# A change to a kernel

A Trainium2 kernel in Tile. Each change is traced through the code before it is run; then its result is given, and at the end why.

## The inputs

From the reference program:

~~~python
D_MODEL = 1024
BATCH = 1
SEQ = 256
DEPTH = 1
DN_HEADS = 8
DN_HEAD_DIM = 128
DN_WIDTH = DN_HEADS * DN_HEAD_DIM
DN_CONV = 5
CHUNK = 64
SC_WIDTH = D_MODEL
SC_CONV = 3
N_BRANCH = 2
IN_SIZES = (3 * DN_WIDTH, DN_WIDTH, 2 * DN_HEADS, 2 * DN_HEADS, 3 * SC_WIDTH, N_BRANCH * D_MODEL)
IN_WIDTH = sum(IN_SIZES)
N_EXPERTS = 32
TOP_K = 4
D_FF = D_MODEL
SWIGLU_LIMIT = 7.0
SWIGLU_ALPHA = 1.702
MOE_BLOCK = 256
EPS = 1e-6
kernel_name = "hybrid_gdn_shortconv_moe_adaln_encoder"
_drawn_inputs = setup_inputs
def setup_inputs(seed: int = 0) -> dict:
    key = jax.random.key(seed)
    ks = jax.random.split(key, 24)
    nrm = lambda k, shape, s: jax.random.normal(k, shape, jnp.float32) * s
    dt = jnp.exp(jax.random.uniform(ks[6], (DEPTH, 2, DN_HEADS), jnp.float32,
                                    math.log(1e-3), math.log(1e-1)))
    return {
        "x": nrm(ks[0], (BATCH, SEQ, D_MODEL), 1.0),
        "c": nrm(ks[1], (BATCH, D_MODEL), 1.0),
        "ada_w": nrm(ks[2], (DEPTH, D_MODEL, 6 * D_MODEL), 0.5 * D_MODEL ** -0.5),
        "ada_b": nrm(ks[3], (DEPTH, 6 * D_MODEL), 0.02),
        "norm1_w": 1.0 + nrm(ks[4], (DEPTH, D_MODEL), 0.02),
        "w_in": nrm(ks[5], (DEPTH, D_MODEL, IN_WIDTH), D_MODEL ** -0.5),
        "conv_qkv_w": nrm(ks[7], (DEPTH, DN_CONV, 3 * DN_WIDTH), DN_CONV ** -0.5),
        "a_log": jnp.log(jax.random.uniform(ks[8], (DEPTH, 2, DN_HEADS), jnp.float32, 1.0, 16.0)),
        "dt_bias": dt + jnp.log(-jnp.expm1(-dt)),
        "onorm_w": 1.0 + nrm(ks[9], (DEPTH, DN_HEAD_DIM), 0.02),
        "w_up_a": nrm(ks[10], (DEPTH, DN_WIDTH, D_MODEL), DN_WIDTH ** -0.5),
        "conv_sc_w": nrm(ks[11], (DEPTH, SC_CONV, SC_WIDTH), SC_CONV ** -0.5),
        "w_out_sc": nrm(ks[12], (DEPTH, SC_WIDTH, D_MODEL), SC_WIDTH ** -0.5),
        "w_o": nrm(ks[13], (DEPTH, D_MODEL, D_MODEL), D_MODEL ** -0.5),
        "norm2_w": 1.0 + nrm(ks[14], (DEPTH, D_MODEL), 0.02),
        "router_w": nrm(ks[15], (DEPTH, D_MODEL, N_EXPERTS), D_MODEL ** -0.5),
        "router_b": nrm(ks[16], (DEPTH, N_EXPERTS), 0.01),
        "moe_w1": nrm(ks[17], (DEPTH, N_EXPERTS, D_MODEL, 2 * D_FF), D_MODEL ** -0.5),
        "moe_b1": nrm(ks[18], (DEPTH, N_EXPERTS, 2 * D_FF), 0.01),
        "moe_w2": nrm(ks[19], (DEPTH, N_EXPERTS, D_FF, D_MODEL), D_FF ** -0.5),
        "moe_b2": nrm(ks[20], (DEPTH, N_EXPERTS, D_MODEL), 0.01),
        "final_norm_w": 1.0 + nrm(ks[21], (D_MODEL,), 0.02),
    }
def setup_inputs(seed=0):
    import zlib
    import numpy as np
    out = dict(_drawn_inputs(seed))
    spreads = {}
    factors = {'norm1_w': 4.619,
     'onorm_w': 63.264,
     'norm2_w': 80.808,
     'router_b': 156.96,
     'moe_b1': 200.0,
     'moe_b2': 200.0,
     'final_norm_w': 21.367}
    for name, (base, spread) in spreads.items():
        noise = np.random.default_rng([zlib.crc32(name.encode()), seed]).standard_normal(out[name].shape)
        drawn = base * np.exp(spread * noise) if base else spread * noise
        out[name] = __import__('jax').numpy.asarray(drawn.astype(out[name].dtype))
    for name, factor in factors.items():
        out[name] = (out[name] * factor).astype(out[name].dtype)
    return out
~~~

## The kernel

This version passes the check below. Parts that the changes do not touch are left out, as marked.

~~~python
from contextlib import ExitStack
from itertools import cycle, zip_longest
import concourse.bass as bass
import concourse.tile as tile
from concourse import mybir
from concourse.bass import ds
from concourse._compat import with_exitstack
from concourse.masks import make_identity
FT = mybir.dt.float32
FR = mybir.dt.float32r
BF = mybir.dt.bfloat16
I32 = mybir.dt.int32
AF = mybir.ActivationFunctionType
OP = mybir.AluOpType
PSUM = bass.MemoryType.PSUM
DRAM = bass.MemoryType.DRAM
T = 256
D = 1024
KT = D // 128
H = 8
NE = 32
# ... lines 22 to 25 left out
NQ = 8
QS = 256
GROUPS = ((2, 2, 2, 2), (3, 1, 2, 2))
FF = 1024
# ... lines 30 to 39 left out
    return bass.AP(tensor=ap.tensor, offset=ap.offset, ap=[[width, n], [1, width]])
def bcast_rows(ap, n, parts=128):
    return bass.AP(tensor=ap.tensor, offset=ap.offset, ap=[[0, parts], [1, n]])
@with_exitstack
def encoder_block(ctx, tc, x, c, ada_w, ada_b, norm1_w, w_in, conv_qkv_w, a_log, dt_bias, onorm_w,
# ... lines 45 to 47 left out
    V, A, G, PE = nc.vector, nc.scalar, nc.gpsimd, nc.tensor
# ... lines 49 to 51 left out
    consts = ctx.enter_context(tc.tile_pool(name="consts", bufs=1))
    dram = ctx.enter_context(tc.tile_pool(name="dram", bufs=1, space=DRAM))
    ident = consts.tile([128, 128], FT, name="ident")
    make_identity(nc, ident)
    ecol = consts.tile([128, 2], FT, name="ecol")
# ... lines 57 to 59 left out
    one_f = consts.tile([128, 128], FT, name="one_f")
# ... lines 61 to 69 left out
    pin = tc.keep_in_program_order
    def rsqrt(dst, src):
        n = src.shape[1]
        G.tensor_tensor(dst, src, half_m.to_broadcast([128, n]), op=OP.pow)
    xv = x[0].rearrange("(t p) d -> p t d", p=128)
    col1 = consts.tile([128, 89], FT, name="col1")
    col2 = consts.tile([128, 120], FT, name="col2")
    mod = consts.tile([128, 48], FT, name="mod")
# ... lines 78 to 83 left out
    keep = ctx.enter_context(tc.tile_pool(name="keep", bufs=1, side="right"))
    pm = ctx.enter_context(tc.tile_pool(name="pm", bufs=1, space=PSUM))
    def bank(tag, bufs, n=512):
        return pm.tile([128, n], FT, name=tag, tag=tag, bufs=bufs)
    accs = cycle(("mm", "dd", "dd", "mm", "mm", "dd"))
    def misc(n=512):
        return pm.tile([128, n], FT, name="misc", tag="pt", bufs=2)
    def acc():
        return pm.tile([128, 512], FT, name="acc", tag=next(accs), bufs=3)
    def w1_bias(pa, bsel, b1c, pss, parts=(0, 1, 2, 3), first=False, pinned=False):
        for c in parts:
            b = 32 * c
            i = PE.matmul(pss[c], bsel[b:b + 32, pa * 128:(pa + 1) * 128], b1c[b:b + 32], start=first, stop=not first,
                          tile_position=(b, 0), skip_group_check=True)
            if pinned:
                tc.keep_in_program_order(i)
# ... lines 100 to 103 left out
        return wk.tile(shape, dt, name=name, tag="hx", bufs=2)
    with ExitStack() as mix:
        late = mix.enter_context(tc.tile_pool(name="late", bufs=1))
        stream = mix.enter_context(tc.tile_pool(name="stream", bufs=1))
        early = ExitStack()
        ep = early.enter_context(tc.tile_pool(name="early", bufs=1, side="right"))
# ... lines 110 to 157 left out
        raw_pool, pinned, raw_more, raw_n = [(ep, 6)], [], [], [0]
        def load_raw(src, col, n, half=None):
# ... lines 160 to 178 left out
        def ada_mm(j):
            w = load_raw(ada_w, j * 256, 256)
            ps = bank("pt", 2)
            for k in range(KT):
                g = (k % 4) * 32
                PE.matmul(ps[g:g + 32, 0:256], crep[:, k, 0:32], w[:, k, :], start=k < 4, stop=k >= 4,
                          tile_position=(0, g), skip_group_check=True)
# ... lines 186 to 213 left out
        def split(job, behind=False):
            if job.parts:
                return
            src = job.cut(job.load())
# ... lines 218 to 251 left out
        def chunk(src, col, n=256):
# ... lines 253 to 263 left out
        def proj(src, col, act, post, lo="vv"):
            ld, box = chunk(src, col), []
            def mm(i):
                def f(wh, wl):
                    if i == 0:
                        box.append(bank("mm", 3))
                    three_pass(box[0][:, i * T:(i + 1) * T], wh, wl, *act())
                return f
# ... lines 272 to 274 left out
        def early_mm(j, parts, tiles, behind=False):
# ... lines 276 to 293 left out
        for j in range(4):
# ... lines 295 to 317 left out
            ks = slice(2 * j, 2 * j + 2)
# ... lines 319 to 326 left out
            for i in range(2):
                wh, wl = (ep.tile([128, 2, 512], FR, name=n, tag=n, bufs=4) for n in ("wh", "wl"))
                src = w[:, :, i * 512:(i + 1) * 512]
# ... lines 330 to 341 left out
        tmp = mix.enter_context(tc.tile_pool(name="dtmp", bufs=8))
# ... lines 343 to 360 left out
            def f():
                for w in what:
                    fetched[w] = fetch(*w)
# ... lines 364 to 416 left out
        dp = ctx.enter_context(tc.tile_pool(name="delta", bufs=1, side="right"))
# ... lines 418 to 469 left out
        def conv_silu(ps, tile0, dst):
            acc = t2("cacc")
            th = t2("cth2")
# ... lines 473 to 511 left out
        def delta2(hp):
            hs = slice(2 * hp, 2 * hp + 2)
            pv = pv_ps.pop(hp)
            rk = rqk[:, 1, hs]
# ... lines 516 to 567 left out
            def f():
                for b in range(b0, b1):
                    n = 31 - b
                    V.tensor_tensor(X1[:, 0:n, 0:b + 1], X2[:, b + 1:32, b:b + 1].to_broadcast([128, n, b + 1]),
                                    E[:, b:b + 1, 0:b + 1].to_broadcast([128, n, b + 1]), op=OP.mult)
                    V.tensor_tensor(E[:, b + 1:32, 0:b + 1], E[:, b + 1:32, 0:b + 1], X1[:, 0:n, 0:b + 1],
                                    op=OP.subtract)
# ... lines 575 to 591 left out
            def f():
                for g in gs:
                    py = bank("dd", 3)
                    m0 = d * 16 + g * 4
                    for j in range(4):
                        PE.matmul(py[:, j * 128:(j + 1) * 128], ed[d][:, g * 4 + j, :], LTf[:, m0 + j, :],
                                  start=True, stop=True)
                    V.tensor_tensor(LTf[:, m0:m0 + 4], py.rearrange("p (m n) -> p m n", m=4), mask_b[d], op=OP.mult)
# ... lines 600 to 670 left out
            def f():
                p = bank("dd", 3)
                for j in range(4):
                    h = 4 * g + j
                    for d in range(2):
                        PE.matmul(p[:, j * 128:(j + 1) * 128], AT[d][:, h, cc], uA[:, d, h, cc],
                                  start=d == 0, stop=d == 1)
                V.tensor_tensor(qs_[:, 4 * g:4 * g + 4, cc], p.rearrange("p (h n) -> p h n", h=4),
                                qs_[:, 4 * g:4 * g + 4, cc], op=OP.add)
                junk = tmp.tile([128, 128], FT, name="junk", tag="junk", bufs=1)
                for j in range(4):
                    h = 4 * g + j
                    A.activation(junk, qs_[:, h, cc], AF.Square, accum_out=osq[:, h, cc:cc + 1])
            return f
        def o_scale(g):
            def f():
                hs = slice(4 * g, 4 * g + 4)
                V.tensor_scalar(fq[:, hs], rqk[:, 0, hs], 128.0 ** -0.5, None, op0=OP.mult)
                V.tensor_tensor(osq[:, hs], osq[:, hs], fq[:, hs], op=OP.mult)
                V.tensor_tensor(osq[:, hs], osq[:, hs], fq[:, hs], op=OP.mult)
                V.tensor_scalar(osq[:, hs], osq[:, hs], 1.0 / 128, EPS, op0=OP.mult, op1=OP.add)
                rsqrt(fl(orr[:, hs]), fl(osq[:, hs]))
                V.tensor_tensor(orr[:, hs], orr[:, hs], fq[:, hs], op=OP.mult)
                for h in range(4 * g, 4 * g + 4):
                    for cc in range(2):
                        if ("aa", "aa")[g][cc] == "a":
                            A.activation(qs_[:, h, cc], qs_[:, h, cc], AF.Copy, scale=orr[:, h, cc:cc + 1])
                        else:
                            V.tensor_scalar(qs_[:, h, cc], qs_[:, h, cc], orr[:, h, cc:cc + 1], None, op0=OP.mult)
# ... lines 700 to 706 left out
            def f():
                sz = fetch("siz_d", hp)
                p = bank("dd", 3)
                for i, cc, o in four:
                    PE.transpose(p[:, o:o + 128], qs_[:, 2 * hp + i, cc], ident)
                ot = t2("ot")
                hs = slice(2 * hp, 2 * hp + 2)
                V.scalar_tensor_tensor(ot, pair(p), onw, sz, op0=OP.mult, op1=OP.mult)
                A.copy(oh_box[0][:, hs], ot)
                V.tensor_tensor(oh_box[1][:, hs], ot, oh_box[0][:, hs].bitcast(FT), op=OP.subtract)
            return f
        yb_box, sb2_box, gbs = [], [], {}
        def yb_alloc():
            raw_more.clear()
            yb_box.append(late.tile([128, KT, T], FR, name="ybh", tag="a8c"))
            yb_box.append(late.tile([128, KT, T], FR, name="ybl", tag="a8d"))
# ... lines 723 to 728 left out
        def ui_jobs(i):
            def post(ps):
                cg = cgs[i]
                V.tensor_tensor(cg, pair(ps), cg, op=OP.mult)
                acc = t2("sacc")
# ... lines 734 to 742 left out
        def bg_jobs(i):
            def post(ps):
                acc = cgs.pop(i)
# ... lines 746 to 774 left out
        def ada_half(lot, q, kh):
# ... lines 776 to 778 left out
            c0 = 2048 + (4 * lot + q) * 512
# ... lines 780 to 812 left out
        def router_load():
            rbox.append(stream.tile([128, KT, 36], FT, name="rw", tag="crep")[:, :, 0:NE])
            rbox.append(consts.tile([128, NE], FT, name="rb"))
            rbox.append(consts.tile([128, 2, 4], FT, name="ssp"))
# ... lines 817 to 819 left out
        def w_half():
# ... lines 821 to 824 left out
            if i == NHALF - 2:
                pair_box.append(wp_box[0].tile([128, 2, 2, 2, 512], FT, name="wst", tag="pair", bufs=1))
# ... lines 827 to 829 left out
        def w1_tile(p, k, m, regs):
            w = w_half()
            src = (moe_w1[0, 2 * p + m:2 * p + m + 1] if p < 2 else moe_w1[0, ds(regs[2 * (p % 2) + m], 1)])
# ... lines 833 to 860 left out
        def load_x1():
            s_box.append(late.tile([128, KT, T], FR, name="sh", tag="a8c"))
            s_box.append(late.tile([128, KT, T], FR, name="sl", tag="a8d"))
            x1_box.append(keep.tile([128, 2, D], FT, name="x1", tag="x1"))
# ... lines 865 to 868 left out
        def route_t(i, ts=(0, 1)):
            def f():
                x1 = x1_box[0]
                if ts[0] == 0:
                    xTs.append(tmp.tile([128, 2, 2, 128], FT, name="xT", tag="t4"))
                xT, n = xTs[i], len(ts)
                p = bank("dd", 3)[:, 0:n * 256].rearrange("p (t k n) -> p t k n", t=n, k=2)
                for j, t in enumerate(ts):
                    for kk in range(2):
                        m = PE.transpose(p[:, j, kk], x1[:, t, (2 * i + kk) * 128:(2 * i + kk + 1) * 128], ident)
                        if n == 1:
                            pin(m)
                if n == 2:
                    A.copy(xT, p)
                else:
                    (V.tensor_copy if "av"[ts[0]] == "v" else A.copy)(xT[:, ts[0]], p[:, 0])
            return f
        def route_m(i, ts=(0, 1)):
            def f():
                if i == 0:
                    pl_box.extend([bank("pt", 2), bank("pt", 2)])
                for t in ts:
                    for kk in range(2):
                        k = 2 * i + kk
                        m = PE.matmul(pl_box[t][:, 0:NE], xTs[i][:, t, kk], rbox[0][:, k],
                                      start=k == 0, stop=k == KT - 1)
                        if i == 3:
                            pin(m)
            return f
# ... lines 898 to 906 left out
        def wo_jobs(i):
            ld, box = chunk(w_o, i * 256), []
            def mm(kh):
                def f(wh, wl):
                    if kh == 0:
                        box.extend([bank("mm", 3), bank("mm", 3)])
                    sh, sl = s_box
                    for t in range(2):
                        o = box[t][:, 0:256]
                        tk = slice(t * 128, (t + 1) * 128)
                        for k4 in range(4):
                            k = 4 * kh + k4
                            PE.matmul(o, sh[:, k, tk], wh[:, k4], start=k == 0, stop=False)
                            PE.matmul(o, sh[:, k, tk], wl[:, k4], start=False, stop=False)
                            PE.matmul(o, sl[:, k, tk], wh[:, k4], start=False, stop=k == KT - 1)
                return f
            def post():
                cs = slice(i * 256, (i + 1) * 256)
                x1 = x1_box[0]
                dx = t2("dx")
                for t in range(2):
                    V.tensor_tensor(dx[:, t], box[t][:, 0:256], gtm_box[0][:, cs], op=OP.mult)
                    V.tensor_tensor(x1[:, t, cs], x1[:, t, cs], dx[:, t], op=OP.add)
                for t in range(2):
                    A.activation(dx[:, t], x1[:, t, cs], AF.Square, accum_out=rbox[2][:, t, i:i + 1])
            return [Job(ld, lambda w, kh=kh: w[:, 4 * kh:4 * kh + 4, :], mm(kh), post if kh else None)
# ... lines 933 to 935 left out
        def nada(n=1):
            return [op for _, op in zip(range(n), ada)]
# ... lines 938 to 947 left out
        nx = lambda it, n: [j for _, j in zip(range(n), it)]
# ... lines 949 to 957 left out
        for i, st in enumerate(steps):
# ... lines 959 to 967 left out
        em.add(list(ada), [o_sum(g, cc) for g in range(2) for cc in range(2)], lambda: prefetch(2), sb2_alloc, router_load, mod_rows)
# ... lines 969 to 973 left out
        for i in range(4):
            if i < 3:
                late_items.append(ahead(*[("sb_d", i + 1)] * (gbe > i + 1), ("siz_d", i + 1)))
            else:
                late_items.append(ahead(("ta_d", 0), ("ta_d", 1)))
# ... lines 979 to 982 left out
        for i in range(3):
            late_items += [wos[i + 1][0], route_t(i), wos[i + 1][1]] + [route_m(i)] * (i < 2)
# ... lines 985 to 991 left out
        for i, it in enumerate(tail):
# ... lines 993 to 997 left out
        def sum_squares():
            V.tensor_reduce(ss2, rbox[2][:, :, 0:3], axis=mybir.AxisListType.X, op=OP.add)
            V.tensor_scalar(ss2, ss2, 1.0 / D, EPS, op0=OP.mult, op1=OP.add)
        ss2 = consts.tile([128, 2], FT, name="ss2")
        def bias_load():
            b1c = dp.tile([128, 512], FT, name="b1c", tag="m2")
            for b in range(4):
                pin(nc.sync.dma_start(b1c[32 * b:32 * b + 32], moe_b1[0][:, 512 * b:512 * b + 512]))
            bsel = tri_ul
            off = 0
            for m, g in enumerate(GROUPS[0]):
                V.tensor_scalar(bsel[:, off:off + 32 * g], ecol[:, 0:1].to_broadcast([128, 32 * g]), float(m), None,
                                op0=OP.is_equal)
                off += 32 * g
            rbox.extend([b1c, bsel])
        pss0, bias_parts = [], []
        def bias0(n, pinned=True):
            if not pss0:
                pss0.extend(acc() for _ in range(4))
# ... lines 1017 to 1025 stand in the diff
        ssp, cbr = rbox[2], rbox[1]
        pin(V.scalar_tensor_tensor(ss2, ssp[:, :, 3], 1.0 / D, ss2, op0=OP.mult, op1=OP.add))
        rs2 = consts.tile([128, 2], FT, name="rs2")
        rsqrt(rs2, ss2)
        lg = consts.tile([128, 2, NE + 4], FT, name="lg")
        V.memset(lg[:, :, NE:NE + 4], -3.0e38)
        for t in range(2):
            pin(V.scalar_tensor_tensor(lg[:, t, 0:NE], pl_box[t][:, 0:NE], rs2[:, t:t + 1], cbr,
                                       op0=OP.mult, op1=OP.add))
    x1 = x1_box[0]
    tap("x1", x1)
    work = ctx.enter_context(tc.tile_pool(name="work", bufs=1))
    moe = ctx.enter_context(tc.tile_pool(name="moe", bufs=1))
    h2h = moe.tile([128, 2, D], FR, name="h2h")
    h2l = moe.tile([128, 2, D], FR, name="h2l")
    def norm_cols(cs):
        for t in range(2):
            A.activation(h2h[:, t, cs], x1[:, t, cs], AF.Copy, scale=rs2[:, t:t + 1])
        for t in range(2):
            pin(V.scalar_tensor_tensor(h2l[:, t, cs], x1[:, t, cs], rs2[:, t:t + 1], h2h[:, t, cs].bitcast(FT),
# ... lines 1046 to 1054 left out
    G.affine_select(out=tri_s, in_=one_f, pattern=[[1, 128]], compare_op=OP.is_gt, fill=0.0,
                    base=0, channel_multiplier=-1)
    tgt = moe.tile([128, NQ, 4], FT, name="tgt")
    G.iota(tgt[:, 0], pattern=[[1, 4]], base=-4, **io)
    for m, (st, b0) in enumerate(((1, 0), (-1, 27), (-1, 13), (1, 14))):
        G.iota(tgt[:, 1:, m], pattern=[[st, NQ - 1]], base=b0, **io)
    erow = moe.tile([128, NE], FT, name="erow")
    G.iota(erow, pattern=[[1, NE]], base=0, **io)
# ... lines 1063 to 1069 stand in the diff
    pidx_i = moe.tile([1, NE], I32, name="pidx_i")
    nov = moe.tile([1, NE + 1], I32, name="nov")
    sel4 = moe.tile([128, 2, 4, NE], FT, name="sel4")
    mr = moe.tile([128, 2, NE + 4], FT, name="mr")
# ... lines 1074 to 1076 left out
    gat = moe.tile([128, 2, 4, NE], FT, name="gat")
    rk = moe.tile([128, 2, NE], FT, name="rk")
    cnt = moe.tile([128, 1], FT, name="cnt")
    key = moe.tile([128, 3], FT, name="key")
    keyr = moe.tile([128, NE], FT, name="keyr")
    def members(q):
        off = 0
        for m, g in enumerate(GROUPS[min(q, 1)]):
            yield 4 * q + m, off, 32 * g
            off += 32 * g
    def bias_rows(q):
        bsel = work.tile([128, QS], FT, name="bsel", tag="bsel", bufs=1)
        for cpos, off, n in members(q):
            V.tensor_copy(bsel[:, off:off + n], perm[:, cpos:cpos + 1].to_broadcast([128, n]))
        return bsel
    prk = misc()
    mx = [moe.tile([128, 8], FT, name=f"mx{t}") for t in range(2)]
    for t in range(2):
        pin(V.max(mx[t], lg[:, t]))
    for t in range(2):
        pin(V.memset(mx[t][:, TOPK:8], -3.0e38))
        pin(V.match_replace(out=mr[:, t], in_to_replace=mx[t], in_values=lg[:, t], imm_value=-3.3e38))
    sel = sel4[:, :, 0]
    pin(V.tensor_tensor(sel, mr[:, :, 0:NE], lg[:, :, 0:NE], op=OP.not_equal))
    tap("lg", lg)
# ... lines 1102 to 1108 stand in the diff
    def spare(tag, cols=512):
        return work.tile([128, cols], FT, name="wst", tag=tag, bufs=2 if tag in ("g", "ysb", "aT") else 1)
    e4 = dp.tile([128, 1024], FT, name="wst", tag="e4")
    for k, m, ts in ((KT - 2, 0, [fw, spare("pg"), spare("pgT")]), (KT - 2, 1, [spare("aT", 1024), spare("aT", 1024)]),
                     (KT - 1, 0, [spare("g"), spare("g"), spare("u"), spare("th")]),
                     (KT - 1, 1, [spare("ysb"), spare("ysb"), e4])):
        c, qs = 0, []
        for t in ts:
            n = t.shape[1]
            nc.sync.dma_start(t, moe_w1[0, m, k * 128:(k + 1) * 128, c:c + n])
# ... lines 1119 to 1126 stand in the diff
            for t in range(2):
                pin(V.tensor_tensor(P[:, t].rearrange("p (m s) -> p m s", m=4),
                                    iota[:, None, 0:64].to_broadcast([128, 4, 64]),
                                    rk[:, t, 0:4, None].to_broadcast([128, 4, 64]), op=OP.is_equal))
            return P
        for t in range(2):
            for cpos, off, n in members(q):
                V.tensor_scalar(P[:, t, off:off + n], iota[:, 0:n], rks[:, 0, t, cpos:cpos + 1], None, op0=OP.is_equal)
        return P
    def gather_part(P, xq, ks):
        p = misc()
        for kk, k in enumerate(ks):
            o = p[:, kk * QS:(kk + 1) * QS]
# ... lines 1140 to 1165 stand in the diff
            for cpos, off, n in members(q):
                V.tensor_scalar(pg[:, t, off:off + n], iota[:, 0:n], rks[:, 0, t, cpos:cpos + 1],
                                rks[:, 1, t, cpos:cpos + 1], op0=OP.is_equal, op1=OP.mult)
# ... lines 1169 to 1175 stand in the diff
    def owners(q):
        return [m for m, g in enumerate(GROUPS[min(q, 1)]) for _ in range(g)]
    def swiglu(n, g_ps, u_ps):
        g = work.tile([128, 512], FT, name="g", tag="g", bufs=2)
        u = work.tile([128, 512], FT, name="u", tag="u", bufs=1)
        th = work.tile([128, 512], FT, name="th", tag="th", bufs=1)
        V.tensor_scalar(g[:n], g_ps[:n], 7.0, None, op0=OP.min)
        A.activation(th[:n], g[:n], AF.Tanh, scale=0.851)
        V.tensor_scalar(u[:n], u_ps[:n], 7.0, -7.0, op0=OP.min, op1=OP.max)
        V.scalar_tensor_tensor(g[:n], u[:n], 1.0, g[:n], op0=OP.add, op1=OP.mult)
        V.scalar_tensor_tensor(g[:n], th[:n], 1.0, g[:n], op0=OP.add, op1=OP.mult)
        return g
# ... lines 1188 to 1226 stand in the diff
        return moe_w2[0, 2 * p + m:2 * p + m + 1] if p < 2 else moe_w2[0, ds(regs[2 * (p % 2) + m], 1)]
    def scaled(ps, c0, n):
        y = work.tile([128, 512], FT, name="ysb", tag="ysb", bufs=2)[:, 0:n]
        V.tensor_tensor(y, ps[:, 0:n], gtf_box[0][:, c0:c0 + n], op=OP.mult)
        return y
    def w2_pair(p, aT, gt, regs, mids={}):
        q, pa = divmod(p, 2)
        own = owners(q)[4 * pa:4 * pa + 4]
        ys = [acc() for _ in range(2)]
        for c in range(4):
            w = []
            for m in range(2):
                t = w_half()
                nc.sync.dma_start(t, w2_rows(p, m, regs)[:, 256 * c:256 * c + 256].rearrange("e (p i) n -> p (e i n)", i=2))
                w.append(t.rearrange("p (i n) -> p i n", i=2))
            for i in range(2):
# ... lines 1243 to 1257 stand in the diff
        c0, n = parts[0][0], sum(n for _, n in parts)
        ys = [acc() for _ in parts]
        nc_ = 2048 // (2 * n)
        for c1 in range(0, 4, nc_):
            w = []
            for m in range(2):
                t = w_half()[:, 0:nc_ * 2 * n].rearrange("p (c i n) -> p c i n", c=nc_, i=2)
                src = w2_rows(p, m, regs)
                for c in range(nc_):
                    nc.sync.dma_start(t[:, c], src[:, 256 * (c1 + c):256 * (c1 + c) + 256, c0:c0 + n]
                                      .rearrange("e (p i) n -> p (e i) n", i=2))
                w.append(t)
            for c in range(nc_):
                for i in range(2):
# ... lines 1272 to 1295 stand in the diff
        V.scalar_tensor_tensor(key[:, 0:1], cnt, 32.0, ecol[:, 0:1], op0=OP.mult, op1=OP.subtract)
        V.scalar_tensor_tensor(keyr, p[:, 0:NE], 32.0, erow, op0=OP.mult, op1=OP.subtract)
        V.tensor_scalar(keyr, keyr, key[:, 0:1], None, op0=OP.is_gt)
        V.tensor_reduce(key[:, 1:2], keyr[:, 4:NE], axis=mybir.AxisListType.X, op=OP.add)
        V.tensor_tensor(key[:, 1:2], key[:, 1:2], ecol[:, 1:2], op=OP.mult)
        V.tensor_scalar(key[:, 2:3], ecol[:, 0:1], 4.0, 0.0, op0=OP.subtract, op1=OP.min)
        V.tensor_tensor(key[:, 1:2], key[:, 1:2], key[:, 2:3], op=OP.add)
        V.tensor_scalar(perm, tgt.rearrange("p q m -> p (q m)"), key[:, 1:2], None, op0=OP.is_equal)
# ... lines 1304 to 1306 left out
            V.scalar_tensor_tensor(ex[:, t], ex[:, t], 1.0, sel[:, t], op0=OP.mult, op1=OP.mult,
                                   accum_out=den[:, t:t + 1])
        V.reciprocal(den, den)
        for t in range(2):
# ... lines 1311 to 1330 stand in the diff
        no = work.tile([128, NE, 8], FT, name="no", tag="u", bufs=1)[0:1]
        V.tensor_tensor(no, ex1[:, :, None].to_broadcast([1, NE, 8]), j32[:, None, :].to_broadcast([1, NE, 8]), op=OP.is_gt)
        nof = moe.tile([1, NE + 1], FT, name="nof")
# ... lines 1334 to 1361 stand in the diff
        c0, n = PARTS[i]
        xv = x1[:, t, c0:c0 + n]
        o = ssf[:, t, i:i + 1]
        junk = work.tile([128, 512], FT, name="junk", tag="th" if eng == "a" else "u", bufs=1)[:, 0:n]
        if eng == "a":
            A.activation(junk, xv, AF.Square, accum_out=o)
        else:
            V.scalar_tensor_tensor(junk, xv, 1.0, xv, op0=OP.mult, op1=OP.mult, accum_out=o)
    def finish_part(xf, i, engs="aa"):
        cs = slice(PARTS[i][0], PARTS[i][0] + PARTS[i][1])
        for t in range(2):
# ... lines 1373 to 1430 stand in the diff
        with tc.For_i(0, NE, 1) as cp:
            pq, gq, ohe = ov[:, 0:2], ov[:, 2:4], ov[:, 4:5]
            V.tensor_copy(pq, rks[:, 0, :, ds(cp, 1)].rearrange("p t e -> p (t e)"))
            V.tensor_copy(gq, rks[:, 1, :, ds(cp, 1)].rearrange("p t e -> p (t e)"))
            V.tensor_copy(ohe, perm[:, ds(cp, 1)])
            e = nc.values_load(pidx_i[0:1, ds(cp, 1)], min_val=0, max_val=NE - 1)
            nb = nc.values_load(nov[0:1, ds(cp, 1)], min_val=0, max_val=8)
            with tc.For_i(0, nb, 1) as b:
# ... lines 1439 to 1445 left out
                p = misc()
                for k in range(KT):
                    n = 0
                    for t in range(2):
                        for hx in (h2h, h2l):
                            PE.matmul(p[:, k * 32:(k + 1) * 32], hx[:, t, k * 128:(k + 1) * 128].bitcast(FT),
                                      Po[:, t], start=n == 0, stop=n == 3, skip_group_check=True)
                            n += 1
                    A.activation(xo[:, k], p[:, k * 32:(k + 1) * 32], AF.Identity, scale=afc[:, k:k + 1],
                                 bias=mod[:, 24 + k:25 + k])
                gto = ov[0:32, 512:768].rearrange("p (t n) -> p t n", t=2)
                p = misc()
                for t in range(2):
                    PE.transpose(p[0:32, t * 128:(t + 1) * 128], Pg[:, t], ident)
                A.copy(gto, p[0:32, 0:T].rearrange("p (t n) -> p t n", t=2))
                aTo = ov[:, 768:1024].rearrange("p (k n) -> p k n", n=32)
                for half in range(2):
                    pss = [acc() for _ in range(2)]
                    for gu in range(2):
                        bs = slice(32 * (2 * gu + half), 32 * (2 * gu + half) + 32)
                        PE.matmul(pss[gu][0:32], ohe[bs].to_broadcast([NE, 32]), b1c[bs],
                                  start=True, stop=False, tile_position=(bs.start, 0), skip_group_check=True)
                    for k in range(KT):
                        wo = wp_box[0].tile([128, 2, 2, 512], FT, name="wst", tag="wst")[:, 0]
                        for gu in range(2):
                            c0 = gu * FF + half * 512
                            nc.sync.dma_start(wo[:, gu], moe_w1[0, ds(e, 1), k * 128:(k + 1) * 128, c0:c0 + 512]
                                              .rearrange("e p n -> p (e n)"))
                        for gu in range(2):
                            PE.matmul(pss[gu][0:32], xo[:, k], wo[:, gu], start=False, stop=k == KT - 1,
                                      skip_group_check=True)
                    act_t(32, swiglu(32, *pss), aTo[:, half * 4:half * 4 + 4, :])
                for half in range(2):
                    y = acc()
                    for f in range(KT):
                        wo = wp_box[0].tile([128, 2, 2, 512], FT, name="wst", tag="wst")[:, 0]
                        nc.sync.dma_start(wo[:, 0], moe_w2[0, ds(e, 1), f * 128:(f + 1) * 128,
                                                           half * 512:(half + 1) * 512]
                                          .rearrange("e p n -> p (e n)"))
                        PE.matmul(y[0:32], aTo[:, f], wo[:, 0], start=f == 0, stop=f == KT - 1,
                                  skip_group_check=True)
                    yo = work.tile([128, 512], FT, name="ysb", tag="ysb", bufs=2)[0:32]
                    V.tensor_tensor(yo, y[0:32], gtf_box[0][0:32, half * 512:(half + 1) * 512], op=OP.mult)
                    combine([gto], [yo], half * 512, 512)
        for i in range(len(PARTS) - 1):
            finish_part(xf, i)
    finish_part(xf, len(PARTS) - 1, "av")
    ss3 = moe.tile([128, 2], FT, name="ss3")
    rs3 = moe.tile([128, 2], FT, name="rs3")
    V.tensor_reduce(ss3, ssf, axis=mybir.AxisListType.X, op=OP.add)
    V.tensor_scalar(ss3, ss3, 1.0 / D, EPS, op0=OP.mult, op1=OP.add)
# ... lines 1497 to 1503 left out
_INS = ['x', 'c', 'ada_w', 'ada_b', 'norm1_w', 'w_in', 'conv_qkv_w', 'a_log', 'dt_bias', 'onorm_w', 'w_up_a',
        'conv_sc_w', 'w_out_sc', 'w_o', 'norm2_w', 'router_w', 'router_b', 'moe_w1', 'moe_b1', 'moe_w2',
        'moe_b2', 'final_norm_w']
_OUTS = [((1, 256, 1024), 'float32')]
def kernel(**inputs):
# ... lines 1509 to 1515 left out
    for name in _INS:
        a = _np.ascontiguousarray(inputs[name])
        arrays[f"in_{name}_dram"] = a
        args.append(nc.dram_tensor(f"in_{name}_dram", a.shape, _mybir.dt.from_np(a.dtype), kind="ExternalInput").ap())
    for i, (shape, dtype) in enumerate(_OUTS):
        dt = _mybir.dt.from_np(_np.dtype(dtype))
        args.append(nc.dram_tensor(f"out_{i}_dram", shape, dt, kind="ExternalOutput").ap())
# ... lines 1523 to 1527 left out
~~~

## The check

Each version is built for the chip and then run in the instruction-level simulator with its race detector on. The run must end, and the outputs must be finite and agree with the reference within bounds. A version can fail by a data race, a semaphore race, a deadlock, NaN or inf, wrong values, a read of memory that it has not written, or a refusal by the build. The simulator fills memory that was never written with NaN and refuses most reads of bytes that still belong to an earlier tile. Tile gives a tile its slot at its first write; tiles of one tag take their slots in the order in which the code first writes them, while other ready work may be reordered; a deadlock over slots is found when the kernel is built.

## Change 1, to the kernel above

~~~diff
--- before.py
+++ after.py
@@ -1017,9 +1017,14 @@
                 bias_parts.extend(range(4))
             w1_bias(0, rbox[4], rbox[3], pss0, bias_parts[:n], True, pinned)
             del bias_parts[:n]
-        nbs = (0, 1, 2, 1)
-        last = [route_t(3, (0,)), lambda: bias0(nbs[0]), route_m(2), sum_squares, route_t(3, (1,)), lambda: bias0(nbs[1], True),
-                route_m(3, (0,)), route_m(3, (1,)), lambda: bias0(nbs[2])]
+        busy_box = []
+        def busy(n):
+            if not busy_box:
+                busy_box.append(bank("mm", 3))
+            for _ in range(n):
+                pin(PE.matmul(busy_box[0][:, 0:128], ident, one_f, start=True, stop=True, skip_group_check=True))
+        last = [route_t(3, (0,)), route_m(2), sum_squares, route_t(3, (1,)), lambda: busy(3),
+                route_m(3, (0,)), route_m(3, (1,)), lambda: bias0(4), lambda: busy(3)]
         em.add(lambda: prefetch(100), *last)
         em.run()
         tap("oh", oh_box[0].bitcast(FT))
@@ -1063,7 +1068,6 @@
     j32 = moe.tile([1, 8], FT, name="j32")
     G.iota(j32, pattern=[[32, 8]], base=0, **io)
     b1c, bsel0 = rbox[3:5]
-    b2c = work.tile([128, 256], FT, name="b2c", tag="bsel", bufs=1)
     fw = moe.tile([128, D], FT, name="fw")
     rks = moe.tile([128, 2, 2, NE], FT, name="rks")
     perm = moe.tile([128, NE], FT, name="perm")
@@ -1102,7 +1106,7 @@
     pin(PE.matmul(prk[:, 0:NE], tri_s, sel[:, 0], start=True, stop=True, skip_group_check=True))
     pin(PE.matmul(prk[:, NE:2 * NE], one_f, sel[:, 0], start=True, stop=False, skip_group_check=True))
     pin(PE.matmul(prk[:, NE:2 * NE], tri_s, sel[:, 1], start=False, stop=True, skip_group_check=True))
-    bias0(1)
+    busy(4)
     norm_cols(slice(0, 256))
     pin(V.scalar_tensor_tensor(rk, prk[:, 0:2 * NE].rearrange("p (t e) -> p t e", t=2), 1.0, sel,
                                op0=OP.add, op1=OP.mult))
@@ -1119,8 +1123,11 @@
             qs += [t[:, o:o + 512] for o in range(0, n, 512)]
             c += n
         pre.setdefault((0, k), []).append(qs)
-    for b in range(4):
-        nc.sync.dma_start(b2c[32 * b:32 * b + 32], moe_b2[0][:, 256 * b:256 * b + 256])
+    held = [pin]
+    def mm(*a, **kw):
+        return held[0](PE.matmul(*a, **kw))
+    def tr(*a, **kw):
+        return held[0](PE.transpose(*a, **kw))
     def slots_of(q):
         P = work.tile([128, 2, QS], FR, name="P", tag="P", bufs=1)
         if q == 0:
@@ -1140,26 +1147,15 @@
             n = 0
             for t in range(2):
                 for hx in (h2h, h2l):
-                    i = PE.matmul(o, hx[:, t, k * 128:(k + 1) * 128], P[:, t],
+                    mm(o, hx[:, t, k * 128:(k + 1) * 128], P[:, t],
                                   start=n == 0, stop=n == 3, skip_group_check=True)
                     n += 1
-                    if len(ks) == 1:
-                        pin(i)
             if k % 2:
                 V.tensor_scalar(xq[:, k], o, afc[:, k:k + 1], mod[:, 24 + k:25 + k], op0=OP.mult, op1=OP.add)
             else:
                 A.activation(xq[:, k], o, AF.Identity, scale=afc[:, k:k + 1], bias=mod[:, 24 + k:25 + k])
     def xq_tile():
         return work.tile([128, KT, QS], FT, name="XT", tag="XT", bufs=1)
-    def gather(P, mids={}):
-        xq = xq_tile()
-        for k2 in range(KT // 2):
-            if k2 in mids:
-                mids[k2]()
-            gather_part(P, xq, (2 * k2, 2 * k2 + 1))
-        if KT // 2 in mids:
-            mids[KT // 2]()
-        return xq
     def gates_of(q):
         pg = work.tile([128, 2, QS], FT, name="pg", tag="pg", bufs=1)
         for t in range(2):
@@ -1169,7 +1165,7 @@
         p = misc()
         for pa in range(2):
             for t in range(2):
-                PE.transpose(p[:, (pa * 2 + t) * 128:(pa * 2 + t + 1) * 128], pg[:, t, pa * 128:(pa + 1) * 128], ident)
+                tr(p[:, (pa * 2 + t) * 128:(pa * 2 + t + 1) * 128], pg[:, t, pa * 128:(pa + 1) * 128], ident)
         gt = work.tile([128, 2, 2, 128], FT, name="pgT", tag="pgT", bufs=1)
         A.copy(gt, p.rearrange("p (a t n) -> p a t n", a=2, t=2))
         return gt
@@ -1188,39 +1184,39 @@
     def act_t(n, g, dst):
         p = misc()
         for f in range(4):
-            PE.transpose(p[:, f * 128:f * 128 + n], g[:n, f * 128:(f + 1) * 128], ident[:n, :n])
+            tr(p[:, f * 128:f * 128 + n], g[:n, f * 128:(f + 1) * 128], ident[:n, :n])
         A.activation(dst, p.rearrange("p (f n) -> p f n", f=4)[:, :, :n], AF.Copy, scale=0.5)
-    def w1_pair(p, xq, bsel, pss, regs, mid):
+    def w1_pair(p, xq, bsel, pss, regs, mids):
         q, pa = divmod(p, 2)
         own = owners(q)[4 * pa:4 * pa + 4]
         if p:
-            w1_bias(pa, bsel, b1c, pss, first=True)
+            w1_bias(pa, bsel, b1c, pss, first=True, pinned=True)
         for k in range(KT):
             w = w1_load(p, k, regs)
             for c in range(4):
                 for j in range(4):
-                    pin(PE.matmul(pss[c][j * 32:(j + 1) * 32], xq[:, k, (4 * pa + j) * 32:(4 * pa + j + 1) * 32],
+                    mm(pss[c][j * 32:(j + 1) * 32], xq[:, k, (4 * pa + j) * 32:(4 * pa + j + 1) * 32],
                                   w[own[j] % 2][c], start=False, stop=k == KT - 1,
-                                  tile_position=(0, 32 * j), skip_group_check=True))
+                                  tile_position=(0, 32 * j), skip_group_check=True)
             if p == 0 and k < KT - 2:
                 gather_part(P0, xq, (k + 2,))
-            if k == 3:
-                mid()
+            for f in mids.get(k, ()):
+                f()
         return [swiglu(128, pss[half], pss[2 + half]) for half in range(2)]
-    def to_ff(gs, hold=lambda i: i):
+    def to_ff(gs):
         aT = work.tile([128, KT, 128], FT, name="aT", tag="aT", bufs=2)
         for half in range(2):
             ps = misc()
             for i in range(4):
                 c0 = 256 * (i // 2) + i % 2
-                hold(PE.transpose(ps[:, i * 128:(i + 1) * 128], gs[half][:, c0:c0 + 255:2], ident))
+                tr(ps[:, i * 128:(i + 1) * 128], gs[half][:, c0:c0 + 255:2], ident)
             A.activation(aT[:, 4 * half:4 * half + 4], ps.rearrange("p (f n) -> p f n", f=4), AF.Copy, scale=0.5)
         return aT
-    def combine(gt, ysb, c0, n, hold=lambda i: i):
+    def combine(gt, ysb, c0, n):
         for t in range(2):
             p = misc()
             for pa in range(len(ysb)):
-                hold(PE.matmul(p[:, 0:n], gt[pa][:, t], ysb[pa], start=pa == 0, stop=pa == len(ysb) - 1))
+                mm(p[:, 0:n], gt[pa][:, t], ysb[pa], start=pa == 0, stop=pa == len(ysb) - 1)
             xv = x1[:, t, c0:c0 + n]
             V.tensor_tensor(xv, xv, p[:, 0:n], op=OP.add)
     def w2_rows(p, m, regs):
@@ -1243,15 +1239,12 @@
                 f = 2 * c + i
                 for h in range(2):
                     for j in range(4):
-                        pin(PE.matmul(ys[h][j * 32:(j + 1) * 32], aT[:, f, j * 32:(j + 1) * 32],
+                        mm(ys[h][j * 32:(j + 1) * 32], aT[:, f, j * 32:(j + 1) * 32],
                                       w[own[j] % 2][:, i, 512 * h:512 * h + 512], start=f == 0, stop=f == KT - 1,
-                                      tile_position=(0, 32 * j), skip_group_check=True))
-            if c in mids:
-                mids[c]()
-        def finish(hold=lambda i: i):
-            for h in range(2):
-                combine([gt[:, pa]], [scaled(ys[h], 512 * h, 512)], 512 * h, 512, hold)
-        return finish
+                                      tile_position=(0, 32 * j), skip_group_check=True)
+            for f in mids.get(c, ()):
+                f()
+        return [lambda h=h, y=scaled(ys[h], 512 * h, 512): combine([gt[:, pa]], [y], 512 * h, 512) for h in range(2)]
     def w2_cols(p, parts, aT, gt, regs, mids={}):
         q, pa = divmod(p, 2)
         own = owners(q)[4 * pa:4 * pa + 4]
@@ -1272,24 +1265,22 @@
                     f = 2 * (c1 + c) + i
                     for y, (o, no) in zip(ys, parts):
                         for j in range(4):
-                            pin(PE.matmul(y[j * 32:(j + 1) * 32, 0:no], aT[:, f, j * 32:(j + 1) * 32],
+                            mm(y[j * 32:(j + 1) * 32, 0:no], aT[:, f, j * 32:(j + 1) * 32],
                                           w[own[j] % 2][:, c, i, o - c0:o - c0 + no], start=f == 0, stop=f == KT - 1,
-                                          tile_position=(0, 32 * j), skip_group_check=True))
-                if c1 + c in mids:
-                    mids[c1 + c]()
+                                          tile_position=(0, 32 * j), skip_group_check=True)
+                for f in mids.get(c1 + c, ()):
+                    f()
         for y, (o, no) in zip(ys, parts):
-            combine([gt[:, pa]], [scaled(y, o, no)], o, no, pin)
+            combine([gt[:, pa]], [scaled(y, o, no)], o, no)
     gtf_box = []
-    def route_rest():
-        gtf = dp.tile([128, D], FT, name="gtf", tag="e4")
-        gtf_box.append(gtf)
+    def route_counts():
         for t in range(2):
             V.tensor_copy(sel4[:, t, 1:4], sel4[:, t, 0:1].to_broadcast([128, 3, NE]))
         p = misc()
-        PE.matmul(p[:, 0:NE], one_f, sel4[:, 0, 1], start=True, stop=False, skip_group_check=True)
-        PE.matmul(p[:, 0:NE], one_f, sel4[:, 1, 1], start=False, stop=True, skip_group_check=True)
-        for t in range(2):
-            PE.matmul(p[:, NE:NE + 1], sel4[:, t].rearrange("p b e -> p (b e)"), one_f[:, 0:1],
+        mm(p[:, 0:NE], one_f, sel4[:, 0, 1], start=True, stop=False, skip_group_check=True)
+        mm(p[:, 0:NE], one_f, sel4[:, 1, 1], start=False, stop=True, skip_group_check=True)
+        for t in range(2):
+            mm(p[:, NE:NE + 1], sel4[:, t].rearrange("p b e -> p (b e)"), one_f[:, 0:1],
                       start=t == 0, stop=t == 1, skip_group_check=True)
         V.tensor_copy(cnt, p[:, NE:NE + 1])
         V.tensor_scalar(ecol[:, 1:2], ecol[:, 0:1], 4.0, None, op0=OP.is_ge)
@@ -1311,20 +1302,22 @@
             V.tensor_scalar(gat[:, t], ex[:, t, None, :].to_broadcast([128, 4, NE]), den[:, t:t + 1], None, op0=OP.mult)
         p = misc()
         for t in range(2):
-            PE.transpose(p[0:NE, t * 128:(t + 1) * 128], rk[:, t], ident)
-            PE.transpose(p[:, (2 + t) * 128:(3 + t) * 128], gat[:, t].rearrange("p b e -> p (b e)"), ident)
+            tr(p[0:NE, t * 128:(t + 1) * 128], rk[:, t], ident)
+            tr(p[:, (2 + t) * 128:(3 + t) * 128], gat[:, t].rearrange("p b e -> p (b e)"), ident)
         rT = work.tile([NE, 2, 128], FT, name="rT", tag="ysb", bufs=2)
         A.copy(rT, p[0:NE, 0:256].rearrange("p (t n) -> p t n", t=2))
         gT = work.tile([128, 2, 128], FT, name="gT", tag="ysb", bufs=2)
         A.copy(gT, p[:, 256:512].rearrange("p (t n) -> p t n", t=2))
+        return rT, gT
+    def route_order(rT, gT):
         p = misc()
         for i, src in enumerate((rT, gT)):
             for t in range(2):
-                PE.matmul(p[:, (2 * i + t) * NE:(2 * i + t + 1) * NE], src[0:NE, t], perm[0:NE], start=True, stop=True)
+                mm(p[:, (2 * i + t) * NE:(2 * i + t + 1) * NE], src[0:NE, t], perm[0:NE], start=True, stop=True)
         V.tensor_copy(rks, p[:, 0:4 * NE].rearrange("p (i t e) -> p i t e", i=2, t=2))
         p = misc()
-        PE.matmul(p[0:1, 0:NE], ecol[0:NE, 0:1], perm[0:NE], start=True, stop=True)
-        PE.matmul(p[0:1, NE:2 * NE], cnt[0:NE], perm[0:NE], start=True, stop=True)
+        mm(p[0:1, 0:NE], ecol[0:NE, 0:1], perm[0:NE], start=True, stop=True)
+        mm(p[0:1, NE:2 * NE], cnt[0:NE], perm[0:NE], start=True, stop=True)
         V.tensor_copy(pidx_i, p[0:1, 0:NE])
         ex1 = moe.tile([1, NE], FT, name="ex1")
         V.tensor_tensor(ex1, p[0:1, NE:2 * NE], capr[0:1], op=OP.subtract)
@@ -1334,28 +1327,44 @@
         V.tensor_reduce(nof[:, 0:NE], no, axis=mybir.AxisListType.X, op=OP.add)
         V.tensor_reduce(nof[:, NE:NE + 1], nof[:, 0:NE], axis=mybir.AxisListType.X, op=OP.add)
         V.tensor_copy(nov, nof)
-        for h in range(2):
+    def gate_rows(h):
+            if h == 0:
+                gtf_box.append(dp.tile([128, D], FT, name="gtf", tag="e4"))
+            gtf = gtf_box[0]
             p = misc()
             for k in range(4):
-                PE.matmul(p[:, 128 * k:128 * k + 128], mod[:, 40 + 4 * h + k:41 + 4 * h + k].to_broadcast([128, 128]), ident,
+                mm(p[:, 128 * k:128 * k + 128], mod[:, 40 + 4 * h + k:41 + 4 * h + k].to_broadcast([128, 128]), ident,
                           start=True, stop=True, skip_group_check=True)
             A.copy(gtf[:, 512 * h:512 * h + 512], p)
+    def second_bias():
+        both = work.tile([128, 512], FT, name="b2", tag="th", bufs=1)
+        b2c, gT = both[:, 0:256], both[:, 256:512].rearrange("p (t n) -> p t n", t=2)
+        for b in range(4):
+            nc.scalar.dma_start(b2c[32 * b:32 * b + 32], moe_b2[0][:, 256 * b:256 * b + 256])
+        p = misc()
+        for t in range(2):
+            tr(p[:, t * 128:(t + 1) * 128], gat[:, t].rearrange("p b e -> p (b e)"), ident)
+        A.copy(gT, p[:, 0:256].rearrange("p (t n) -> p t n", t=2))
         for b in range(4):
             bs = slice(32 * b, 32 * b + 32)
-            V.tensor_tensor(b2c[bs], b2c[bs], gtf[bs, 256 * b:256 * b + 256], op=OP.mult)
-        for t in range(2):
-            for b in range(4):
+            V.tensor_tensor(b2c[bs], b2c[bs], gtf_box[0][bs, 256 * b:256 * b + 256], op=OP.mult)
+        def rows(t, bs):
+            def f():
                 p = misc()
-                PE.matmul(p[:, 0:256], gT[32 * b:32 * b + 32, t], b2c[32 * b:32 * b + 32], start=True, stop=True,
-                          tile_position=(32 * b, 0), skip_group_check=True)
-                xv = x1[:, t, b * 256:(b + 1) * 256]
-                V.tensor_tensor(xv, xv, p[:, 0:256], op=OP.add)
+                for i, b in enumerate(bs):
+                    mm(p[:, 256 * i:256 * i + 256], gT[32 * b:32 * b + 32, t], b2c[32 * b:32 * b + 32], start=True, stop=True,
+                       tile_position=(32 * b, 0), skip_group_check=True)
+                xv = x1[:, t, 512 * (bs[0] // 2):512 * (bs[0] // 2) + 512]
+                V.tensor_tensor(xv, xv, p, op=OP.add)
+            return f
+        return [rows(t, bs) for t in range(2) for bs in ((0, 1), (2, 3))]
     P0 = slots_of(0)
     xq = xq_tile()
     for k2 in range(1, 4):
         norm_cols(slice(256 * k2, 256 * k2 + 256))
     for k in range(2):
         gather_part(P0, xq, (k,))
+    busy(2)
     PARTS = ((0, 512), (512, 256), (768, 256))
     ssf = moe.tile([128, 2, len(PARTS)], FT, name="ssf")
     def square(t, i, eng="a"):
@@ -1373,58 +1382,77 @@
             square(t, i, engs[t])
         for t in range(2):
             V.tensor_tensor(xf[:, t, cs], x1[:, t, cs], fw[:, cs], op=OP.mult)
-    def final_row():
-        for h, tag in enumerate(("pg", "P")):
-            row = work.tile([128, 512], FT, name="row", tag=tag, bufs=1)[0:1]
-            nc.sync.dma_start(row, bass.AP(tensor=final_norm_w.tensor, offset=final_norm_w.offset + 512 * h,
-                                           ap=[[D, 1], [1, 512]]))
-            p = misc()
-            PE.matmul(p, one_f[0:1], row, start=True, stop=True)
-            A.copy(fw[:, 512 * h:512 * h + 512], p)
-    aTs, gts, regs, gs, bsel = {}, {}, [None] * NQ, {}, bsel0
+    def final_row(h):
+        row = work.tile([128, 512], FT, name="row", tag="u", bufs=1)[0:1]
+        nc.scalar.dma_start(row, bass.AP(tensor=final_norm_w.tensor, offset=final_norm_w.offset + 512 * h,
+                                       ap=[[D, 1], [1, 512]]))
+        p = misc()
+        mm(p, one_f[0:1], row, start=True, stop=True)
+        A.copy(fw[:, 512 * h:512 * h + 512], p)
+    aTs, gts, regs, gs, bsel, sums = {}, {}, [None] * NQ, {}, bsel0, {}
     NP = 2 * NQ
-    def first_product(p):
-        nonlocal xq, bsel
+    Ps, turned = {}, []
+    def first_product(p, mids):
         q, pa = divmod(p, 2)
-        nxt = []
         if pa == 0 and q:
             _, regs[q] = nc.values_load_multi_w_load_instructions(
                 pidx_i[0:1, 4 * q:4 * q + 4], engines=[mybir.EngineType.SP], min_val=0, max_val=NE - 1)
-        def mid():
-            if p == 2:
-                final_row()
-            if pa == 1:
-                gts[q] = gates_of(q)
-                if q + 1 < NQ:
-                    nxt.append(slots_of(q + 1))
-        gs[p] = w1_pair(p, xq, bsel, [acc() for _ in range(4)] if p else pss0, regs[q], mid)
+        gs[p] = w1_pair(p, xq, bsel, pss0 if p == 0 else [acc() for _ in range(4)], regs[q], mids)
+    def turn(p):
+        aTs[p] = to_ff(gs.pop(p))
+    def gates(q):
+        gts[q] = gates_of(q)
+    def slots(q):
+        Ps[q] = slots_of(q)
+    def second_product(p, mids):
+        sums[p] = w2_pair(p, aTs.pop(p), gts[p // 2], regs[p // 2], mids)
+    for p in range(NP):
+        q, pa = divmod(p, 2)
+        at = {k: [] for k in range(KT)}
+        for i, f in enumerate(sums.pop(p - 2, ())):
+            at[i].append(f)
+        if p == 1:
+            at[1].append(lambda: route_order(*turned))
+            at[6].append(lambda: turn(0))
+        if p == 2:
+            at[4].append(lambda: final_row(0))
+            at[5].append(lambda: final_row(1))
+        if p == 3:
+            at[2].append(lambda: turned.extend(second_bias()))
+            for i in range(4):
+                at[4 + i].append(lambda i=i: turned[2 + i]())
+        if pa:
+            at[4 - (p == 3)].append(lambda: gates(q))
+            if q + 1 < NQ:
+                at[3].append(lambda: slots(q + 1))
+        first_product(p, at)
         if p == 0:
-            route_rest()
-        if nxt:
-            xq = gather(nxt.pop())
-            bsel = bias_rows(q + 1)
-    def second_product(p, mids={}):
-        return w2_pair(p, aTs.pop(p), gts[p // 2], regs[p // 2], mids)
-    for p in range(NP - 1):
-        first_product(p)
+            turned.extend(route_counts())
         if p == 4:
             n_over = nc.values_load(nov[0:1, NE:NE + 1], min_val=0, max_val=8 * NE)
             pin(V.memset(warm, 0.0))
             pin(A.activation(warm, warm, AF.Tanh))
             pin(G.memset(half_m, -0.5))
         if p:
-            second_product(p - 1)()
-        aTs[p] = to_ff(gs.pop(p))
-    first_product(NP - 1)
-    def turn():
-        aTs[NP - 1] = to_ff(gs.pop(NP - 1), pin)
-    finish = second_product(NP - 2, {1: turn})
+            at = {c: [] for c in range(4)}
+            if p == 1:
+                for h in range(2):
+                    at[h].append(lambda h=h: gate_rows(h))
+            if pa and q + 1 < NQ:
+                xq = xq_tile()
+                for c in range(4):
+                    at[c].append(lambda c=c: gather_part(Ps[q + 1], xq, (2 * c, 2 * c + 1)))
+            at[1 if p == NP - 1 else 2].append(lambda: turn(p))
+            second_product(p - 1, at)
+            if pa and q + 1 < NQ:
+                bsel = bias_rows(q + 1)
     xf = work.tile([128, KT, QS], FT, name="XT", tag="XT", bufs=1).rearrange("p (t a) b -> p t (a b)", t=2)
-    last = (NP - 1, aTs[NP - 1], gts[NQ - 1], regs[NQ - 1])
-    w2_cols(last[0], PARTS[0:2], *last[1:], {0: lambda: finish(pin)})
+    last = (aTs[NP - 1], gts[NQ - 1], regs[NQ - 1])
+    w2_cols(NP - 1, PARTS[0:2], *last, {i: [f] for i, f in enumerate(sums.pop(NP - 2))})
     for i in range(2):
         finish_part(xf, i)
-    w2_cols(last[0], PARTS[2:3], *last[1:])
+    w2_cols(NP - 1, PARTS[2:3], *last)
+    held[0] = lambda i: i
     with tc.If(n_over > 0):
         ov = work.tile([128, KT, 128], FT, name="over", tag="aT", bufs=2).rearrange("p b n -> p (b n)")
         V.tensor_tensor(rks[:, 0], rks[:, 0], capr[:, None, :].to_broadcast([128, 2, NE]), op=OP.subtract)
~~~

### Trace

1. Hunks in order.
- `busy(n)` is new: one `bank("mm", 3)` tile, written by pinned `ident` x `one_f` matmuls. `bias0` is now called once with 4; `busy(3)` runs before it and after it.
- `b2c` (tag "bsel") and its sync DMAs are removed; `bias0(1)` becomes `busy(4)`.
- `mm`/`tr` pin the main loop's MoE matmuls and transposes that go through them in program order; `gather` is removed; `mids` become lists.
- `w2_pair` runs `scaled` at once (two "ysb" tiles) and defers `combine`.
- `route_rest` is split into `route_counts`, `route_order`, `gate_rows` (tag "e4") and `second_bias` (tag "th"; `rows` now puts two b in one `misc()` tile).
- `busy(2)` is added after the first gathers; `final_row(h)` uses tag "u".
- The main loop is rescheduled; `held[0]` is unpinned before `tc.If`.

2. Slots of "mm" and "dd", 3 each. `accs` yields mm, dd, dd, mm, mm, dd. The busy tile is first written before `route_m(3,(0,))`. The last `wo_jobs` boxes (2 mm) may still be live, so 3 are in use; they are freed by `post`, which waits on no later PE work. `pss0` takes mm, dd, dd, mm, so with busy there are 3 mm and 2 dd: it fits. The last busy write is `busy(2)`, before p=0, so its slot is freed. For p=1 `pss` is mm, dd, mm, dd; one dd waits for swiglu(0), which depends only on earlier matmuls. `ys` of product 0 is dd, mm; p=2 is mm, dd, mm, dd; `ys` of product 1 is dd, mm; p=3 is mm, dd, mm, dd. The `ys` are freed by `scaled`, which runs at once. No cycle forms here.

3. `bias0(4)` runs four row tiles `tile_position=(b, 0)` for b = 0, 32, 64, 96, but writes `pss[c]`, four different tiles. Two live tiles never share a bank, so this is safe. `busy` uses the full array with start and stop set, and writes its own bank.

4. Tag "g" (bufs 2). swiglu(p) takes both slots and `turn(p)` frees them. `turn(0)` sits at k=6 of p=1, before swiglu(1) at the end of that loop. `turn(p)` for p≥1 sits inside `second_product(p-1)`, before swiglu(p+1). The order is acyclic.

5. Tag "aT" (bufs 2). `aTs[0]` is written in p=1, after the spares are read at k=6 of p=0. `aTs[p]` is written while `aTs[p-1]` is live, and `aTs[p-2]` is already consumed. At most two are live.

6. Tag "ysb" (bufs 2). The spares are read at k=7 of p=0. `rT` and `gT` are then read by `route_order` at k=1 of p=1. `scaled` of product 0 comes at the end of p=1, and its combines run at k=0 and k=1 of p=2 (`sums.pop(p - 2)`). At the tail `sums[14]` is combined at c=0 and c=1 of `w2_cols` (n=768, `nc_` = 2048//1536 = 1, so c1+c takes 0..3), before that call's own `scaled`. Both slots are free in time.

7. Tag "pgT" (bufs 1). `gts[q-1]` is last read by the combine of product 2q-1, at k=0 and k=1 of p=2q+1. `gates(q)` runs at k=4 of that p (k=3 for p=3), later on PE. `gts[0]` is made at k=4 of p=1, before product 0. The late-bound lambdas on q, p and `xq` all run inside their own trip, where the values are right.

8. Tags "XT", "P", "bsel". The new `xq` is written inside `second_product(p-1)`, after `w1_pair(p)` has finished reading the old one. `slots(q+1)` at k=3 follows the last gathers from the earlier P (`P0` by k=5 of p=0). `bias_rows(q+1)` follows the bias matmul of the odd p. `pidx_i` and `nov` are written at p=1, before the loads at p=2 and p=4. These close.

9. Tags "e4", "u", "th". `gtf` is written at c=0 and c=1 of product 0, after the `e4` spare is read at p=0, and before the first `scaled`. `final_row(0)` at k=4 of p=2 takes "u" after swiglu(1); its `mm` frees it for k=5. `both` takes "th" at k=2 of p=3, after swiglu(2); it is read by `rows` at k=4..7 and freed before swiglu(3). `turned` keeps rT, gT at indices 0 and 1, so `turned[2 + i]` are the four `rows`. All 128 partitions of `b2c` are loaded by four DMAs, and `gT` is copied from 256 transposed columns. The DMAs come from the ACT queue, plain fp32, which is legal. The multiply `b2c[bs]` by `gtf[bs, ...]` starts both inputs on the same partition. The column arithmetic holds: bs=(0,1) gives x1 columns 0:512, bs=(2,3) gives 512:1024.

10. The PSUM writes in `rows`. The old code called `p = misc()` once per b, so each row tile had its own tile. The new code reads:
`p = misc()` then `for i, b in enumerate(bs): mm(p[:, 256 * i:256 * i + 256], gT[32 * b:32 * b + 32, t], b2c[32 * b:32 * b + 32], start=True, stop=True, tile_position=(32 * b, 0), ...)`.
- `misc()` is [128, 512] fp32, 2048 bytes per partition, exactly one bank.
- First call, t=0, bs=(0,1): i=0 uses row tile 0 (K=32, partitions 0-31) and writes columns 0:256, bytes 0-1023, on all 128 partitions. i=1 uses row tile 32 and writes bytes 1024-2047 of the same bank, on the same four quadrants.
- Last call, t=1, bs=(2,3): row tiles 64 and 96, again one bank.

Does anything order the two matmuls? They are adjacent on PE with nothing between them. `pin` keeps issue order only; it is not a completion wait. The columns are disjoint, so no data dependency exists, and Tile gives two TensorE instructions queue order only, which is not enough across row tiles. The Trainium skill, "TensorE: Matmul & The Clock Gate", states that matmuls in distinct row groups run concurrently, starting a few ns apart. The Trainium skill, "PSUM — Partial Sum Buffer", states that two TensorE writes from different row tiles of one tiling mode into one bank and quadrant collide, and that software must synchronize them. With 256 columns each, the writes overlap in time. The written-bits alone do no harm, since each matmul has `start=True` and nothing accumulates. The fault is the unordered pair in one bank: a PSUM bank conflict, first met at k=4 of p=3.

11. The other multi-write PSUM tiles. The `mm` calls of `w1_pair` and `w2_pair` use column tiles `(0, 32 * j)` on disjoint quadrants. `route_order` uses partitions 0:32 for every matmul, one row tile. `gate_rows` and the transposes use the full array. The overflow loop keeps the row tiles of its bias matmuls in separate `pss[gu]` tiles. `w1_load` and `w_half` are left out; their call order is unchanged by the diff. "pt" tiles (bufs 2) are each freed by a reader that depends on earlier PE work only.

12. Weighing. The slot orders of steps 2 to 9 show no cycle under the pinned PE order, and every new name is written before it is read. Space shrinks or stays level. The one fault is step 10: two row tiles write one PSUM bank with only queue order between them, on every schedule, four times. The forecast is a data race in the form of a PSUM bank conflict in `rows` of `second_bias`; a slot deadlock from unseen lines ranks well below it.

Verdict before the run: it fails with a data race (chance of passing: 10 in 100).

### Result

The version failed with a data race.

~~~text
PsumBankConflict: PSUM bank conflict (core 0): PE WRITE(misc_6014) and the earlier PE WRITE(misc_6014) both use PSUM bank 6, partitions 0-31, and nothing orders them: the earlier instruction is PE instruction #3634 and engine PE is only synchronized with PE instructions through #3597. PSUM collision: two Tensor Engine matmuls from different row tiles (stationary operands at SBUF partitions 0 and 32, tiling mode 32x128) write the same PSUM bank quadrant (partitions 0-127 and 0-127) without ordering. The PE array runs different row tiles of one tiling mode concurrently; on trn2 this is NRT error 1004 (PSUM_COLLISION) at 4 or more fp32 columns per matmul and silently wrong sums at 1-2 columns.
Prior Instruction I-6015 :  PE Matmult wait:S[Activation_49]>=389 out=[dt.float32@misc_6014_set:[[512, 128], [1, 256]]] in=[dt.float32@b2_5936_set:[[512, 32], [1, 256]], dt.float32@b2_5936_set+256:[[512, 32], [1, 128]]] start_tensor_calc=True stop_tensor_calc=True tile_size=(32, 128) tile_position=(0, 0) 
Current Instruction I-6016 :  PE Matmult out=[dt.float32@misc_6014_set+256:[[512, 128], [1, 256]]] in=[dt.float32@b2_5936_set+16384:[[512, 32], [1, 256]], dt.float32@b2_5936_set+16640:[[512, 32], [1, 128]]] start_tensor_calc=True stop_tensor_calc=True tile_size=(32, 128) tile_position=(32, 0)  update:S[PE_49]+=2
~~~

## Trying a fix

Step 10 found this fault. `misc_6014` is the tile `p` of the first `rows` call: I-6015 at `tile_position=(0, 0)` writes columns 0:256, and I-6016 at `(32, 0)` writes from +256, both in PSUM bank 6. One `misc()` tile per b separates the row tiles.

~~~diff
--- before.py
+++ after.py
@@ -1351,10 +1351,10 @@
         def rows(t, bs):
             def f():
-                p = misc()
-                for i, b in enumerate(bs):
-                    mm(p[:, 256 * i:256 * i + 256], gT[32 * b:32 * b + 32, t], b2c[32 * b:32 * b + 32], start=True, stop=True,
+                for b in bs:
+                    p = misc()
+                    mm(p[:, 0:256], gT[32 * b:32 * b + 32, t], b2c[32 * b:32 * b + 32], start=True, stop=True,
                        tile_position=(32 * b, 0), skip_group_check=True)
-                xv = x1[:, t, 512 * (bs[0] // 2):512 * (bs[0] // 2) + 512]
-                V.tensor_tensor(xv, xv, p, op=OP.add)
+                    xv = x1[:, t, 256 * b:256 * b + 256]
+                    V.tensor_tensor(xv, xv, p[:, 0:256], op=OP.add)
             return f
         return [rows(t, bs) for t in range(2) for bs in ((0, 1), (2, 3))]
~~~

Two live tiles never share a bank, and a reused "pt" slot waits for the `V.tensor_tensor` that reads it, so no two row tiles meet in one bank. Each `rows` call now takes two "pt" tiles instead of one; both are freed by adds that need only earlier PE work, so no slot cycle is expected. PSUM space is unchanged. What remains is a second fault in the rescheduled loop, hidden because the run stopped here. Chance of passing: 85 in 100.

The patched version passed the check.

The run confirms that separate `misc()` tiles remove the reported race and that no second fault stops the patched version in the simulator; it was not run on a chip. The patch cures the fault. It gives up the packing of two b into one tile with one 512-column add. Pairing the two values of t for one b in a tile would keep the packing, since both matmuls then use one row tile; no run tried that.

## Why change 1 failed

The rule comes from the Trainium skill, "PSUM — Partial Sum Buffer": different row tiles of one tiling mode may not write one bank and quadrant at the same time, and software must synchronize them. Queue order and `pin` do not supply that. The kernel before the change was protected by calling `misc()` once per b.

A chip would be harmed: that page gives error 1004 at 4 or more fp32 columns per matmul, and these write 256.

The trace in hindsight. Step 10 decided it. One side statement is incomplete and one is wrong, and neither touches the verdict. Step 2 says that one dd of p=1 waits for swiglu(0); `pss0` holds two of the three mm slots and two of the three dd slots, so one mm waits as well. Step 11 says that the transposes use the full array; `act_t(32, ...)` transposes 32 rows with `ident[:n, :n]`. Their inputs all start at partition 0, so no second row tile enters those banks.

Left-out lines: step 11 relied on `w1_load` and `w_half`; step 2 on the emission order of the last `wo_jobs` boxes; step 9 on the users of tag "e4" in `dp` before the printed `e4` spare.

The program built, which settles step 12's doubt about a slot deadlock. The patched version differs from the failing one only in `rows` and passed, so the slot closings of steps 2 to 9 and the finding of step 11 that no other tile conflicts hold in the simulator, on the paths that the run took; nothing printed shows whether it entered the overflow loop under `tc.If(n_over > 0)`. The failing run stopped at the first pair, so the packed bs=(2,3) conflict was never shown by a run. The trace named no second fault.

To carry over. When a change packs several matmul outputs into one PSUM tile, compare the row coordinate of each `tile_position`: different row tiles of one tiling mode writing the same bank and quadrants need separate PSUM tiles, or a wait or an explicit drain between them, even at disjoint columns and under pinned program order.
